# A change to a kernel

A Trainium2 kernel in raw Bass. Each change is traced through the code before it is run; then its result is given, and at the end why.

## The inputs

From the reference program:

~~~python
D_MODEL = 1024
BATCH = 1
SEQ = 1024
DEPTH = 2
DEC_BATCH = 1
DEC_SEQ = 32
PAST_LEN = 512
CHUNK = 64
Q_BLOCK = 128
D_HEAD = 64
H_A = (D_MODEL // 2) // D_HEAD
B_WIDTH = D_MODEL // 2
G_B = 4
B_CHUNK = 128
H_C = (D_MODEL // 2) // D_HEAD
KV_C = max(1, H_C // 4)
H_IDX = 4
D_IDX = 64
TOPK_MAX = 256
D_D = D_MODEL // 2
CONV_W = 3
D_FF = 4 * D_MODEL
N_EVEN = (DEPTH + 1) // 2
N_ODD = DEPTH // 2
EPS = 1e-6
NEG = -1e30
EVEN_SPLITS = (H_A * D_HEAD, H_A * D_HEAD, H_A * D_HEAD, B_WIDTH, B_WIDTH)
ODD_SPLITS = (H_C * D_HEAD, KV_C * D_HEAD, KV_C * D_HEAD, H_IDX * D_IDX, D_IDX, H_IDX, D_D, D_D, D_D)
EVEN_IN = sum(EVEN_SPLITS)
ODD_IN = sum(ODD_SPLITS)
MIX_OUT = H_A * D_HEAD + B_WIDTH
kernel_name = 'hybrid_streaming_encoder_step'
_drawn_inputs = setup_inputs
def setup_inputs(seed: int = 0) -> dict:
    key = jax.random.key(seed)
    ks = iter(jax.random.split(key, 32))
    def nrm(shape, scale=1.0):
        return jax.random.normal(next(ks), shape, jnp.float32) * scale
    def gain(shape):
        return 1.0 + 0.05 * nrm(shape)
    return {
        'x_prompt': nrm((BATCH, SEQ, D_MODEL)),
        'x_sample': nrm((DEC_BATCH, DEC_SEQ, D_MODEL)),
        'cache_a_k': nrm((N_EVEN, DEC_BATCH, PAST_LEN, H_A, D_HEAD)),
        'cache_a_v': nrm((N_EVEN, DEC_BATCH, PAST_LEN, H_A, D_HEAD)),
        'cache_c_k': nrm((N_ODD, DEC_BATCH, PAST_LEN, KV_C, D_HEAD)),
        'cache_c_v': nrm((N_ODD, DEC_BATCH, PAST_LEN, KV_C, D_HEAD)),
        'cache_c_kidx': nrm((N_ODD, DEC_BATCH, PAST_LEN, D_IDX)),
        'state_d_conv': nrm((N_ODD, DEC_BATCH, CONV_W - 1, D_D)),
        'norm_mix_g': gain((DEPTH, D_MODEL)),
        'norm_ffn_g': gain((DEPTH, D_MODEL)),
        'w_in_even': nrm((N_EVEN, D_MODEL, EVEN_IN), D_MODEL ** -0.5),
        'gq_a': gain((N_EVEN, D_HEAD)),
        'gk_a': gain((N_EVEN, D_HEAD)),
        'g_b': gain((N_EVEN, B_WIDTH)),
        'ws_b': nrm((N_EVEN, G_B, B_CHUNK, B_CHUNK), B_CHUNK ** -0.5),
        'bs_b': gain((N_EVEN, G_B, B_CHUNK)),
        'w_out_even': nrm((N_EVEN, MIX_OUT, D_MODEL), MIX_OUT ** -0.5),
        'w_in_odd': nrm((N_ODD, D_MODEL, ODD_IN), D_MODEL ** -0.5),
        'gq_c': gain((N_ODD, D_HEAD)),
        'gk_c': gain((N_ODD, D_HEAD)),
        'conv_w_d': nrm((N_ODD, CONV_W, D_D), CONV_W ** -0.5),
        'w_out_odd': nrm((N_ODD, MIX_OUT, D_MODEL), MIX_OUT ** -0.5),
        'w_ffn1': nrm((DEPTH, D_MODEL, D_FF), D_MODEL ** -0.5),
        'w_ffn2': nrm((DEPTH, D_FF, D_MODEL), D_FF ** -0.5),
    }
def setup_inputs(seed=0):
    import zlib
    import numpy as np
    out = dict(_drawn_inputs(seed))
    spreads = {}
    factors = {'gq_a': 4.208, 'gq_c': 8.0}
    for name, (base, spread) in spreads.items():
        noise = np.random.default_rng([zlib.crc32(name.encode()), seed]).standard_normal(out[name].shape)
        drawn = base * np.exp(spread * noise) if base else spread * noise
        out[name] = __import__('jax').numpy.asarray(drawn.astype(out[name].dtype))
    for name, factor in factors.items():
        out[name] = (out[name] * factor).astype(out[name].dtype)
    return out
~~~

## The kernel

This version passes the check below. Parts that the changes do not touch are left out, as marked.

~~~python
from contextlib import ExitStack
import concourse.bass as bass
from concourse import mybir
F32 = mybir.dt.float32
F32R = mybir.dt.float32r
BF16 = mybir.dt.bfloat16
U32 = mybir.dt.uint32
I32 = mybir.dt.int32
ALU = mybir.AluOpType
ACT = mybir.ActivationFunctionType
P = 128
D = 1024
KT = D // P
TP, TS = 1024, 32
NT = TP + TS
NTT = 9
NCH, CH = 3, NT // 3
FF = 4096
PAST = 512
PT = PAST // P
# ... lines 21 to 26 stand in the diff
UN = 2048
EVEN_IN = 2560
ODD_IN = 2628
EQ, EK, EV, EU, EVB = 0, 4, 8, 12, 16
OQ, OK, OV, OQI, OKI, OB, OC, OH = 0, 4, 5, 6, 8, 9, 13, 17
NZ = 21
ODD_UNITS = [(768, 256), (1024, 68), (0, 256), (256, 256), (512, 256),
             (1092, 256), (1348, 256), (1604, 256), (1860, 256), (2116, 256), (2372, 256)]
U_EIN, U_EOUT, U_F0, U_OIN, U_OOUT, U_F1, U_END = 0, 10, 14, 46, 57, 61, 93
J_N0 = 0
# ... lines 37 to 51 stand in the diff
SCORE0 = [0, 0, 0] + [sum(P * (b + 1) for b in range(2, n)) for n in range(3, 9)]
SC_S = sum(P * (b + 1) for b in range(2, 8))
def tok(i):
    return i * P, (P if i < 8 else TS)
def build_encoder(nc, dram):
    ctx = ExitStack()
    with ctx:
        base = (nc.sbuf_base + 31) // 32 * 32
        def at(name, offset, shape, dtype=F32):
            return nc.alloc_sbuf_tensor_at(name, shape, dtype, offset=base + offset)
        def sem(name):
            return ctx.enter_context(nc.semaphore(name))
        ZB = NT * 4
        o_z = 0
        o_h = o_z + NZ * ZB
        o_w = o_h + 2 * KT * ZB
        o_e = o_w + 6 * UN * 4
# ... lines 69 to 80 stand in the diff
        rstd = at("rstd", o_e, [P, NT])
        ident = at("ident", o_f, [P, P])
        ones = at("ones", o_f + 512, [P, P])
        spread = at("spread", o_f + 1024, [P, P])
        gv = at("gv", o_f + 1536, [P, 64])
        eps = at("eps", o_f + 1792, [P, 1])
        wi = at("wi", o_f + 1824, [P, NTT, 4])
        bs_ = at("bs_", o_f + 1984, [P, 8, 8])
        heads = at("heads", o_f + 2304, [P, 32])
        G_MIX, G_FFN, G_QA, G_KA, G_VB, G_QC, G_KC, G_CW = 0, 16, 32, 33, 34, 38, 39, 40
        vtok = at("vtok", o_h, [P, NTT, 512])
        vbtok = at("vbtok", o_h + 18432, [P, NTT, 512])
# ... lines 93 to 102 stand in the diff
        tri = at("tri", o_e + 4224, [P, P])
        ctri = at("ctri", o_e + 4736, [P, P])
        dneg = at("dneg", o_e + 5248, [P, P])
        wsb = at("wsb", o_e + 5760, [P, 4, P])
        wsT = at("wsT", o_e + 7808, [P, 4, P])
        bsr = at("bsr", o_e + 9856, [1, 512])
        score = at("score", o_e, [P, SC_S + PAST + TS])
        PS = ctx.enter_context(nc.psum_tensor("PS", [P, 8, 512], F32))
        def psz(j):
            s = 3 * (j % 2)
            return PS[:, s:s + 3, 0:CH]
        def tri3(a):
            return a.rearrange("p (c n) -> p c n", c=NCH)
        spill = nc.dram_tensor("x_spill", [P, KT * NT], F32).ap()
        w_stage = [sem("w_stage0"), sem("w_stage1")]
        w_hi_done = sem("w_hi_done")
        w_split = sem("w_split")
        job_done = sem("job_done")
        set_free = [sem("set_free0"), sem("set_free1")]
        consts = sem("consts")
        vecs = sem("vecs")
        x_in = [sem(f"x_in{i}") for i in range(NTT)]
# ... lines 125 to 132 stand in the diff
        spilled = sem("spilled")
# ... lines 134 to 140 stand in the diff
        out_dma = sem("out_dma")
        act_step = sem("act_step")
# ... lines 143 to 145 left out
        class Chain:
            def __init__(self, eng, s):
                self.eng, self.s, self.n, self.loop = eng, s, 0, 0
            def link(self, ins):
                self.mark(ins)
                self.sync()
# ... lines 152 to 161 left out
        def evacuated(eng, j, dj2=0):
            eng.wait_ge(set_free[j % 2], j // 2 + 1 + dj2)
# ... lines 164 to 166 left out
        def gemm_tile(pe, j, slot, nk, wcol, wstep, m, rhs, dj2=0, h0=None):
            if j >= 2:
                pe.wait_ge(set_free[j % 2], j // 2 + dj2)
            out = psz(j)
            for k in range(nk):
                if h0 is not None:
                    pe.wait_ge(h_ready, h0 + k + 1)
                for n, (a, b) in enumerate(((0, 0), (0, 1), (1, 0))):
                    lhs = w_sp[:, slot, a, k * wstep + wcol:k * wstep + wcol + m]
                    for c in range(NCH):
# ... lines 177 to 193 stand in the diff
                for m in range(KT):
                    gemm_tile(pe, j + m, u % 2, 2, m * P, D, P, lambda k, b: hid[:, c % 2, k, b, :], dj2)
            with pe.Fori(0, 7) as i:
                for c in range(2):
# ... lines 198 to 226 stand in the diff
            def down(c, dj2=0, dj=0):
                j = j0 + 2 + 10 * c + (2 if c < 15 else 0)
                for m in range(KT):
                    dve.wait_ge(job_done, j + m + 1 + dj)
                    dve.tensor_tensor(tri3(xT[:, m, :]), psz(j + m), tri3(xT[:, m, :]),
                                      ALU.add).then_inc(set_free[(j + m) % 2], 1)
            up(0)
            with dve.Fori(0, 7) as i:
                for c in (0, 1):
                    up(c + 1, dj2=i * 10, dj=i * 20, dt=i * 4)
                    down(c, dj2=i * 10, dj=i * 20)
            up(15)
            down(14)
            down(15)
        def x_tile_ready(eng, n, m):
            if n == 0:
                eng.wait_ge(xT_ready, NTT)
# ... lines 244 to 264 stand in the diff
            if j >= 2:
                pe.wait_ge(set_free[j % 2], j // 2)
# ... lines 267 to 284 stand in the diff
            act.wait_ge(done, count)
            act.wait_ge(stored, bytes_)
            if b == 4:
                act.wait_ge(y_done, 28)
            for k, s in enumerate(slots):
                act.activation(h[:, k, 0, :], Z[:, s, :], ACT.Copy).then_inc(hi_done, 1)
            act.wait_ge(h_ready, 8 * (b + 1))
            act.dma_start(xT[:, :, :].rearrange("p k n -> p (k n)"), spill).then_inc(x_back, 16)
        def dve_mix(dve, b, slots):
            for k, s in enumerate(slots):
                dve.wait_ge(hi_done, 8 * b + k + 1)
                dve.tensor_tensor(h[:, k, 1, :], Z[:, s, :], h[:, k, 0, :].bitcast(F32),
                                  ALU.subtract).then_inc(h_ready, 1)
# ... lines 298 to 309 stand in the diff
        zr = sem("zr")
        zn = sem("zn")
        def act_znorm(act, groups, r, j0, vb=False):
            evacuated(act, j0 - 1)
            evacuated(act, j0 - 2)
            slots = [s + i for s, cnt, _ in groups for i in range(cnt)] + ([EVB + i for i in range(4)] if vb else [])
            for n, s in enumerate(slots):
                act.activation(sq[:, n, :], Z[:, s, :], ACT.Square).then_inc(zsq, 1)
            for i, (_, cnt, _) in enumerate(groups):
                act.wait_ge(job_done, j0 + i + 1)
                act.activation(tri3(sq[0:32 * cnt, r + i, :]), psz(j0 + i)[0:32 * cnt], ACT.Sqrt,
                               bias=eps[0:32 * cnt, 0:1]).then_inc(set_free[(j0 + i) % 2], 1)
            if vb:
                act.wait_ge(job_done, j0 + 3)
                act.activation(tri3(sq[:, r + 2, :]), psz(j0 + 2), ACT.Sqrt, bias=eps[:, 0:1],
                               scale=1.0 / 512).then_inc(set_free[j0 % 2], 1)
        def pe_zsums(pe, groups, r, j0, q0, vb=False):
            n = 0
            for i, (_, cnt, _) in enumerate(groups):
                j = j0 + i
                pe.wait_ge(set_free[j % 2], j // 2)
# ... lines 331 to 336 left out
                mm.then_inc(job_done, 1)
            if vb:
                j = j0 + 2
                pe.wait_ge(set_free[j % 2], j // 2)
# ... lines 341 to 357 left out
        def dve_znorm(dve, ch, groups, r, j0, vb=False):
# ... lines 359 to 375 left out
        v_turned, v_read = sem("v_turned"), sem("v_read")
# ... lines 377 to 421 left out
        def pe_spatial(pe):
            pe.wait_ge(ws_in, 32)
            pe.wait_ge(turn_rd[0], NTT)
            pe.wait_ge(turn_rd[1], NTT)
# ... lines 426 to 440 left out
        def dve_spatial(dve, ch):
# ... lines 442 to 445 left out
            for i in range(NTT):
# ... lines 447 to 449 left out
                dve.tensor_tensor(u, PS[:, i % 4, :].rearrange("p (g q) -> p g q", g=4)[:, :, 0:m], u,
                                  ALU.mult).then_inc(sg_rd, 1)
        STEPS = []
        for p_ in range(4):
            for qc_ in range(2):
                for kt_ in range(4 * qc_ + 3, -1, -1):
                    for e_ in range(2):
# ... lines 457 to 463 stand in the diff
        a_t = sem("a_t")
        a_w = sem("a_w")
        a_pv = sem("a_pv")
        a_o = sem("a_o")
        def span(s):
            p, qc, kt, e = STEPS[s]
            return max(0, kt * P - qc * QC)
        def group_of(s):
            return 2 * STEPS[s][0] + STEPS[s][1]
        def first(s):
            return STEPS[s][2] == 4 * STEPS[s][1] + 3
        def last(s):
# ... lines 476 to 500 stand in the diff
                    c0 = span(s)
                    pe.wait_ge(a_w, s + 1)
# ... lines 503 to 563 stand in the diff
        b_z = sem("b_z")
        b_na = sem("b_na")
# ... lines 566 to 577 left out
        def pe_sample_stick(pe):
            pe.wait_ge(b_in, 32)
            pe.wait_ge(a_o, 8)
# ... lines 581 to 585 left out
            for kt in range(5):
# ... lines 587 to 589 left out
                for hh in range(NH):
                    e, p = hh % 2, hh // 2
                    r = slice(64 * e, 64 * e + 64)
                    key = kpT[r, p, kt * P:(kt + 1) * P] if kt < 4 else Z[r, EK + p, TP:NT]
# ... lines 594 to 613 left out
        def dve_sample_stick(dve, ch):
# ... lines 615 to 617 left out
            for kt in range(5):
                n = P if kt < 4 else TS
                dve.wait_ge(b_z, kt + 1)
                b0 = 4 + 2 * (kt % 2)
                ch.link(dve.tensor_scalar(sz[0:n, kt, :].rearrange("p (e c) -> p e c", e=2),
                                          PS[0:n, b0:b0 + 2, 0:P], HD ** -0.5, None, ALU.mult))
                if kt == 4:
                    for hh in range(NH):
                        x = sz[0:TS, kt, hh * TS:(hh + 1) * TS]
                        ins = dve.tensor_tensor(x, x, dneg[0:TS, 0:TS], ALU.add)
# ... lines 628 to 631 left out
            for kt in range(5):
                n = P if kt < 4 else TS
                dve.wait_ge(b_l, kt + 1)
                dve.scalar_tensor_tensor(ssp[0:n, kt, :], sz[0:n, kt, :], 0.0, sl[0:n, kt, :],
                                         ALU.max, ALU.add).then_inc(b_sp, 1)
            for kt in range(5):
                n = P if kt < 4 else TS
                dve.wait_ge(b_s, kt + 1)
                dve.scalar_tensor_tensor(sw[0:n, kt, :], PS[0:n, kt, 0:SW], -1.0, sz[0:n, kt, :],
                                         ALU.mult, ALU.add).then_inc(b_t, 1)
# ... lines 642 to 644 left out
        def act_sample_stick(act, ch):
            for kt in range(5):
# ... lines 647 to 650 left out
                act.activation(x, x, ACT.Ln, bias=1.0).then_inc(b_l, 1)
# ... lines 652 to 665 left out
        sel = Z[:, 6:9, 0:D]
        cinp = r2("cinp", 45056, [P, 4, NT + 4])
        st = r2("st", 62016, [P, 4, 72])
        yc = r2("yc", 63168, [P, NT + 2])
# ... lines 670 to 675 stand in the diff
        kipt = zslot("kipt", 14, [P, PT, P])
        kic = zslot("kic", 15, [P, NTT, 68])
        reach = at("reach", o_z + 6 * ZB, [P, SC_S + PAST + TS], BF16)
        qp = at("qp", o_z + 6 * ZB, [P, 2, NH, P])
        kS = Z[:, 8, :]
        kip_in, kid_in = sem("kip_in"), sem("kid_in")
        i_tp, i_rd = sem("i_tp"), sem("i_rd")
        i_mm, i_relu, i_acc = sem("i_mm"), sem("i_relu"), sem("i_acc")
# ... lines 684 to 698 left out
        def act_z_evac(act, j0, s0, n, func):
            Zf = Z[:, :, :].rearrange("p s n -> p (s n)")
            with act.Fori(0, n // 2) as i:
                for t in range(2):
                    act.wait_ge(job_done, j0 + t + 1 + i * 2)
                    dst = Zf[:, bass.ds(i * (2 * NT) + (s0 + t) * NT, NT)]
                    act.activation(tri3(dst), psz(j0 + t), func).then_inc(set_free[(j0 + t) % 2], 1)
        def pe_odd(pe):
# ... lines 707 to 714 left out
            for i in range(NTT):
                c0, m = tok(i)
                mm = pe.transpose(PS[0:m, i // 7, (i % 7) * 68:(i % 7 + 1) * 68], Z[0:68, OKI, c0:c0 + m],
                                  ident[0:68, 0:68])
            mm.then_inc(i_tp, 1)
            pe.wait_ge(i_rd, 7)
            pe.wait_ge(kid_in, 16)
            for n in range(28):
# ... lines 723 to 741 stand in the diff
                for s in range(2):
                    gemm_in_unit(pe, U_OIN + 2 + s, J_OIN + 2 * s, du=i * 2, dj2=i * 2)
            gemm_in_unit(pe, U_OIN + 10, J_OIN + 16)
# ... lines 745 to 771 left out
            for it in range(72 + 2):
                t = it
                if t < 72:
                    b, hh = t // 8, t % 8
# ... lines 776 to 781 left out
                    b0 = 2 * (t % 2)
# ... lines 783 to 793 left out
                if 0 <= t < 72:
                    b, hh = t // 8, t % 8
# ... lines 796 to 809 left out
                if 0 <= t < 72:
                    b, hh = t // 8, t % 8
# ... lines 812 to 826 left out
                if it % 8 == 3 and it >= 8:
                    turn_out(it // 8 - 1)
            turn_out(8)
            pe.wait_ge(c_at, 9)
            pe_outproj(pe, U_OOUT, J_OOUT, 4)
# ... lines 832 to 839 stand in the diff
                bi = n // 4
                act.wait_ge(i_mm, n + 1)
                if n >= 2:
# ... lines 843 to 849 stand in the diff
                for x, bi in enumerate(ACT_BLOCKS):
                    act.wait_ge(ge_done, 4 * n + x + 1 + dn)
                    m = reach[:, SC0[bi]:SC0[bi] + SCN[bi]]
                    act.activation(m, m, ACT.Copy, accum_out=bs_[:, 2, bi:bi + 1]).then_inc(ge_sum, 1)
            Zf = Z[:, :, :].rearrange("p s n -> p (s n)")
            count(0)
            count(1)
            for a, b, s0 in ((0, 3, OQ), (3, 6, OB - 6)):
                with act.Fori(a, b) as i:
                    for t, steps in enumerate(((2, 3), (4, 5, 6))):
                        for n in steps:
                            count(n, i * 20)
                        act.wait_ge(job_done, J_OIN + t + 1 + i * 2)
                        dst = Zf[:, bass.ds(i * (2 * NT) + (s0 + t) * NT, NT)]
                        act.activation(tri3(dst), psz(J_OIN + t), ACT.Copy).then_inc(set_free[(J_OIN + t) % 2], 1)
            act_z_evac(act, J_OIN + 12, OB + 6, 6, ACT.Copy)
            act_znorm(act, O_HEADS, 5, J_ON)
            for t in range(72):
                b, hh = t // 8, t % 8
# ... lines 869 to 876 left out
        def act_pt(act, t):
# ... lines 878 to 881 left out
            if b < 8:
                n = (b + 1) * P
                act.activation(pT[:, t % 2, 0:n], banks(4, n, P), ACT.Copy).then_inc(c_pt, 1)
            else:
                act.activation(pT[0:TS, t % 2, P:P + TS], PS[0:TS, 4, P:P + TS], ACT.Copy).then_inc(act_step, 1)
                act.activation(pT[:, t % 2, 0:P], PS[:, 4, 0:P], ACT.Copy).then_inc(c_pt, 1)
        def dve_odd(dve, ch):
# ... lines 889 to 897 left out
            for n in range(28):
                bi, hh = n // 4, n % 4
# ... lines 900 to 974 left out
            dve.wait_ge(job_done, J_ON)
# ... lines 976 to 992 left out
            for t in range(72):
                b, hh = t // 8, t % 8
# ... lines 995 to 1004 left out
                dve.tensor_scalar(st[0:m, 1, t:t + 1], st[0:m, 0, t:t + 1], -1.0, None, ALU.mult).then_inc(c_m, 1)
                if t >= 8 and hh == 2:
                    dve_block_norm(dve, ch, b - 1)
                if t >= 8 and hh == 4:
                    dve_block_out(dve, b - 1)
# ... lines 1010 to 1016 stand in the diff
            dve.wait_ge(c_e, 8 * b + 8)
            r = st[0:m, 3, 8 * b:8 * b + 8]
            ch.link(dve.reciprocal(r, st[0:m, 2, 8 * b:8 * b + 8]))
            if b >= 1:
                dve.wait_ge(c_qt, b)
            dve.tensor_tensor(attq[0:m, :].rearrange("p (h d) -> p h d", h=8),
                              PS[0:m, 6, :].rearrange("p (h d) -> p h d", h=8),
                              r.unsqueeze(2).to_broadcast([m, 8, HD]), ALU.mult).then_inc(c_q, 1)
# ... lines 1025 to 1030 left out
        def pool_odd(pool):
            step = [0]
            def link(ins):
                step[0] += 1
                ins.then_inc(y_done, 1)
                pool.wait_ge(y_done, step[0])
            def queries(b):
                c0, m = tok(b)
                if b >= 2:
                    pool.wait_ge(c_l, 8 * (b - 1))
                for e in range(2):
                    pool.tensor_scalar(qp[:, b % 2, e:NH:2, 0:m], Z[:, OQ:OQ + 4, c0:c0 + m], heads[:, e:e + 1],
                                       float(HD), ALU.mult, ALU.mult).then_inc(qp_ready, 1)
# ... lines 1044 to 1119 left out
        out_vb = sem("out_vb")
# ... lines 1121 to 1188 left out
        def _(pool):
# ... lines 1190 to 1202 left out
            def last_job(u):
# ... lines 1204 to 1209 left out
                u0, j0 = (U_F0, J_F0) if u < U_OIN else (U_F1, J_F1)
# ... lines 1211 to 1216 left out
            def split(u, du=0, ds=0, dj=0):
                s = u % 2
                pool.wait_ge(w_stage[s], 16 * (u // 2 + 1) + ds)
                if u >= 2:
                    pool.wait_ge(job_done, last_job(u - 2) + 1 + dj)
                pool.tensor_tensor(w_sp[:, s, 0, :], stage[:, s, :], ones[:, 0:1].to_broadcast([P, UN]),
                                   ALU.mult).then_inc(w_hi_done, 1)
                pool.wait_ge(w_hi_done, u + 1 + du)
                pool.tensor_tensor(w_sp[:, s, 1, :], stage[:, s, :], w_sp[:, s, 0, :].bitcast(F32),
                                   ALU.subtract).then_inc(w_split, 1)
            def split_ffn(u0):
                for n in range(3):
                    split(u0 + n)
                with pool.Fori(0, NCHUNK - 2) as i:
                    for n in (3, 4):
                        split(u0 + n, du=i * 2, ds=i * 16, dj=i * 10)
                split(u0 + 31)
            pool.wait_ge(consts, CONSTS)
            split(0)
            split(1)
# ... lines 1237 to 1243 stand in the diff
                split(u)
            pool_odd(pool)
            for u in range(U_OOUT + 2, U_F1):
                split(u)
            split_ffn(U_F1)
        @block.scalar
        def _(act):
# ... lines 1251 to 1263 left out
            act.wait_ge(spilled, 16)
# ... lines 1265 to 1267 left out
            act_v_turns(act)
            read_even_turns(act, 1)
            act.preload_act_table_set("natural_log_exp_and_others")
# ... lines 1271 to 1283 stand in the diff
                               PS[0:tok(i)[1], 2 * (i % 4):2 * (i % 4) + 2, :], ACT.Copy).then_inc(y_rd[1], 1)
        @block.vector
        def _(dve):
            ch = Chain(dve, dve_step)
            ch.link(dve.memset(heads[:, :], 0.0))
# ... lines 1289 to 1302 left out
            dve_norm(dve, ch, 0)
            dve_znorm(dve, ch, E_HEADS, 12, J_EN, vb=True)
            read_even_turns(dve, 0)
            dve_spatial(dve, ch)
            dve.wait_ge(out_vb, 16)
# ... lines 1308 to 1320 stand in the diff
                                PS[0:tok(i)[1], 2 * (i % 4):2 * (i % 4) + 2, :]).then_inc(y_rd[0], 1)
        @block.tensor
        def _(pe):
            pe.wait_ge(consts, CONSTS)
            for i in range(NTT):
# ... lines 1326 to 1333 left out
            pe.wait_ge(xT_ready, NTT)
# ... lines 1335 to 1344 left out
            pe_spatial(pe)
            pe_stick(pe)
# ... lines 1347 to 1358 stand in the diff
                c0, m = tok(i)
                if i >= 4:
                    pe.wait_ge(y_rd[i % 2], (i - 4) // 2 + 1)
                for k in range(KT):
# ... lines 1363 to 1393 left out
~~~

## The check

Each version is built for the chip and then run in the instruction-level simulator with its race detector on. The run must end, and the outputs must be finite and agree with the reference within bounds. A version can fail by a data race, a semaphore race, a deadlock, NaN or inf, wrong values, a read of memory that it has not written, or a refusal by the build. The simulator fills memory that was never written with NaN and refuses most reads of bytes that still belong to an earlier tile. The race detector takes semaphore waits and drains, with what follows from them, as order. Queue order serves between TensorE's matmuls and transposes, except in the row-tile case below; on another engine it does not order a compute instruction's write after an earlier compute instruction's read, whatever the distance. It also counts as data races, when nothing orders them, two engines on one PSUM bank and 32-partition quadrant, reads included; two matmuls from different row tiles of one tiling mode into one bank and quadrant; and two Pool instructions in which different Q7 cores both read or both write the same 16 partitions, the cores being counted from each operand's start partition. A wait on an engine's compute instruction covers its earlier compute instructions. Most reads of SBUF or PSUM bytes last written under another tensor's name are refused, padding included.

## Change 1, to the kernel above

~~~diff
--- before.py
+++ after.py
@@ -21,6 +21,7 @@
 HD = 64
 NH = 8
 EPS = 1e-6
+SPMAX = 20.0
 NEG = -1e30
 BIG = 1e30
 QC = 512
@@ -37,15 +38,13 @@
 J_EIN = 1
 J_EN = 21
 J_EOUT = J_EN + 11
-J_N1 = J_EOUT + 8
-J_F0 = J_N1 + 1
+J_F0 = J_EOUT + 8
 J_N2 = J_F0 + 160
 J_OI = J_N2 + 1
 J_OIN = J_OI + 3
 J_ON = J_OIN + 18
 J_OOUT = J_ON + 7
-J_N3 = J_OOUT + 8
-J_F1 = J_N3 + 1
+J_F1 = J_OOUT + 8
 NCHUNK = FF // 256
 TOPK = 256
 TOPK_S = (PAST + TS) // 4
@@ -69,12 +68,13 @@
         o_f = o_e + (SC_S + PAST + TS) * 4
         Z = at("Z", o_z, [P, NZ, NT])
         xT = at("xT", o_z, [P, KT, NT])
-        hid = at("hid", o_z + KT * ZB, [P, 2, 2, 2, NT], F32R)
+        hid = at("hid", o_h + 4 * ZB, [P, 2, 2, 2, NT], F32R)
         hnf = at("hnf", o_z + KT * ZB, [P, 2, NT])
-        rbuf = at("rbuf", o_z + 16 * ZB, [P, 2, NT])
+        rbuf = at("rbuf", o_h + 12 * ZB, [P, 2, NT])
+        hz = at("hz", o_z + KT * ZB, [P, 6, 2, NT], F32R)
+        sqt = at("sqt", o_z + 20 * ZB, [P, NT])
         h = at("h", o_h, [P, KT, 2, NT], F32R)
         sq = at("sq", o_h, [P, 16, NT])
-        sqx = at("sqx", o_z + 10 * ZB, [P, KT, NT])
         stage = at("stage", o_w, [P, 2, UN])
         w_sp = at("w_sp", o_w + 2 * UN * 4, [P, 2, 2, UN], F32R)
         xtok = at("xtok", o_h, [P, NTT, D])
@@ -93,10 +93,13 @@
         ktok = at("ktok", o_z + 16 * ZB, [P, NTT, 512])
         abuf = at("abuf", o_h + 18432, [P, 9, QC])
         abuf2 = at("abuf2", o_h + 61440, [P, 3, QC])
-        zs = [abuf[:, i, :] for i in range(4)]
-        sp = [abuf[:, 4 + i, :] for i in range(3)]
-        lb = [abuf[:, 7 + i, :] for i in range(2)]
-        wb = [abuf2[:, i, :] for i in range(3)]
+        spr = at("spr", o_h + 18432, [P, 4, 2, QC], F32R)
+        pair = [at(f"pair{i}", o, [P, 2, QC]) for i, o in enumerate((o_e + 13952, o_z + 20 * ZB, o_e + 5760))]
+        zs = [abuf2[:, 0, :], abuf2[:, 1, :], abuf2[:, 2, :], abuf[:, 8, :], pair[0][:, 0, :], pair[0][:, 1, :]]
+        sp = [pair[1][:, 0, :], pair[1][:, 1, :], pair[2][:, 0, :], pair[2][:, 1, :]]
+        tri_r, ctri_r, ident_r, dneg_r = (at(n, o_e + 11904 + 512 * i, [P, P], F32R)
+                                          for i, n in enumerate(("tri_r", "ctri_r", "ident_r", "dneg_r")))
+        qpa = at("qpa", o_z + EV * ZB, [P, 2, 2, NT])
         kpt = at("kpt", o_h + 36864, [P, PT, 512])
         kpT = at("kpT", o_h + 45056, [P, 4, PAST])
         vpt = at("vpt", o_h + 53248, [P, PT, 512])
@@ -125,8 +128,9 @@
         x_tp = sem("x_tp")
         xT_ready = sem("xT_ready")
         sq_done = sem("sq_done")
+        ss_add = sem("ss_add")
+        ss_done = sem("ss_done")
         rt_done = sem("rt_done")
-        rs_done = sem("rs_done")
         hf_done = sem("hf_done")
         hi_done = sem("hi_done")
         h_ready = sem("h_ready")
@@ -134,7 +138,6 @@
         x_back = sem("x_back")
         z_done = sem("z_done")
         o_added = sem("o_added")
-        r_done = sem("r_done")
         s_done = sem("s_done")
         hhi_done = sem("hhi_done")
         hid_ready = sem("hid_ready")
@@ -177,17 +180,25 @@
                         mm = pe.matmul(out[0:m, c, :], lhs, rhs(k, b)[:, c * CH:(c + 1) * CH],
                                        start=(k == 0 and n == 0), stop=(k == nk - 1 and n == 2))
             mm.then_inc(job_done, 1)
-        def gemm_in_unit(pe, u, j, widths=(P, P), du=0, dj2=0, h0=None):
+        def ffn_h(k, b):
+            return hz[:, k, b, :] if k < 6 else h[:, k - 6, b, :]
+        def gemm_in_unit(pe, u, j, widths=(P, P), du=0, dj2=0, h0=None, rhs=lambda k, b: h[:, k, b, :]):
             pe.wait_ge(w_split, u + 1 + du)
             for t, m in enumerate(widths):
-                gemm_tile(pe, j + t, u % 2, KT, t * P, 256, m, lambda k, b: h[:, k, b, :], dj2,
+                gemm_tile(pe, j + t, u % 2, KT, t * P, 256, m, rhs, dj2,
                           h0 if t == 0 else None)
-        def pe_ffn(pe, u0, j0, blkh, c0):
-            gemm_in_unit(pe, u0, j0, h0=8 * blkh)
+        def pe_ffn(pe, u0, j0, blkh, c0, times):
+            pe.wait_ge(w_split, u0 + 1)
+            gemm_tile(pe, j0, u0 % 2, KT, 0, 256, P, ffn_h, h0=8 * blkh)
+            pe.wait_ge(ss_add, 7 * times)
+            for out, c, n in SS_OUT:
+                mm = pe.matmul(out, ones[:, :], rstd[:, c:c + n], start=True, stop=True, skip_group_check=True)
+            mm.then_inc(ss_done, 1)
+            gemm_tile(pe, j0 + 1, u0 % 2, KT, P, 256, P, ffn_h)
             def chunk(c, first_up=True, du=0, dj2=0, dh=0):
                 u, j = u0 + 2 * c + 1, j0 + 2 + 10 * c
                 if first_up:
-                    gemm_in_unit(pe, u, j, du=du, dj2=dj2)
+                    gemm_in_unit(pe, u, j, du=du, dj2=dj2, rhs=ffn_h)
                     u, j = u + 1, j + 2
                 pe.wait_ge(w_split, u + 1 + du)
                 pe.wait_ge(hid_ready, c0 + 2 * c + 2 + dh)
@@ -198,29 +209,37 @@
                     chunk(c, du=i * 4, dj2=i * 10, dh=i * 4)
             chunk(14)
             chunk(15, first_up=False)
-        def act_ffn(act, ch, j0, c0):
+        SS_OUT = [(PS[:, 6, :], 0, 512), (PS[:, 7, :], 512, 512), (PS[:, 5, 400:400 + TS], TP, TS)]
+        def act_ffn(act, ch, j0, c0, times):
+            act.wait_ge(ss_done, times)
+            act.activation(rstd[:, 0:TP].rearrange("p (b n) -> p b n", b=2), PS[:, 6:8, :], ACT.Sqrt,
+                           bias=eps[:, 0:1], scale=1.0 / D)
+            act.activation(rstd[:, TP:NT], SS_OUT[2][0], ACT.Sqrt, bias=eps[:, 0:1],
+                           scale=1.0 / D).then_inc(rt_done, 1)
+            def up(c, dj2=0, dt=0):
+                j = j0 if c == 0 else j0 + 2 + 10 * (c - 1)
+                for t in range(2):
+                    n = c0 + 2 * c + t
+                    evacuated(act, j + t, dj2)
+                    x = rbuf[:, t, :]
+                    act.activation(x, x, ACT.Square).then_inc(s_done, 1)
+                    act.wait_ge(s_done, n + 1 + dt)
+                    act.activation(hid[:, c % 2, t, 0, :], x, ACT.Copy).then_inc(hhi_done, 1)
+            up(0)
+            with act.Fori(0, 7) as i:
+                for c in (1, 2):
+                    up(c, dj2=i * 10, dt=i * 4)
+            up(15)
+        def dve_ffn(dve, ch, j0, c0, times):
+            dve.wait_ge(rt_done, times)
+            ch.link(dve.reciprocal(rstd[:, :], rstd[:, :]))
             def up(c, dj2=0, dj=0, dt=0):
                 j = j0 if c == 0 else j0 + 2 + 10 * (c - 1)
                 for t in range(2):
                     n = c0 + 2 * c + t
-                    act.wait_ge(job_done, j + t + 1 + dj)
-                    if n >= 2:
-                        act.wait_ge(hid_ready, n - 1 + dt)
-                    act.activation(tri3(rbuf[:, t, :]), psz(j + t), ACT.Relu).then_inc(set_free[(j + t) % 2], 1)
-                    act.wait_ge(s_done, n + 1 + dt)
-                    act.activation(hid[:, c % 2, t, 0, :], rbuf[:, t, :], ACT.Copy).then_inc(hhi_done, 1)
-            up(0)
-            with act.Fori(0, 7) as i:
-                for c in (1, 2):
-                    up(c, dj2=i * 10, dj=i * 20, dt=i * 4)
-            up(15)
-        def dve_ffn(dve, ch, j0, c0):
-            def up(c, dj2=0, dj=0, dt=0):
-                j = j0 if c == 0 else j0 + 2 + 10 * (c - 1)
-                for t in range(2):
-                    n = c0 + 2 * c + t
-                    evacuated(dve, j + t, dj2)
-                    dve.tensor_tensor(rbuf[:, t, :], rbuf[:, t, :], rbuf[:, t, :], ALU.mult).then_inc(s_done, 1)
+                    dve.wait_ge(job_done, j + t + 1 + dj)
+                    dve.scalar_tensor_tensor(tri3(rbuf[:, t, :]), psz(j + t), 0.0, tri3(rstd[:, :]), ALU.max,
+                                             ALU.mult).then_inc(set_free[(j + t) % 2], 1)
                     dve.wait_ge(hhi_done, n + 1 + dt)
                     dve.tensor_tensor(hid[:, c % 2, t, 1, :], rbuf[:, t, :], hid[:, c % 2, t, 0, :].bitcast(F32),
                                       ALU.subtract).then_inc(hid_ready, 1)
@@ -244,21 +263,47 @@
             else:
                 evacuated(eng, {1: J_EOUT, 2: J_F0 + 152, 3: J_OOUT, 4: J_F1 + 152}[n] + m)
         NBLK = [0, 2, 3, 5]
-        NJOB = [J_N0, J_N1, J_N2, J_N3]
-        def sq_of(n):
-            return sqx if n % 2 else sq
+        NJOB = {0: J_N0, 2: J_N2}
+        GAIN = [G_MIX, G_FFN, G_MIX + 8, G_FFN + 8]
+        def act_pre_ffn(act, n):
+            for k in range(KT):
+                x_tile_ready(act, n, k)
+                if k == 0:
+                    act.activation(rstd[:, :], xT[:, 0, :], ACT.Square).then_inc(sq_done, 1)
+                else:
+                    if k >= 2:
+                        act.wait_ge(ss_add, 7 * (n // 2) + k - 1)
+                    act.activation(sqt[:, :], xT[:, k, :], ACT.Square).then_inc(sq_done, 1)
+                if k == 6:
+                    act.wait_ge(job_done, {1: J_F0, 3: J_F1}[n])
+                g = GAIN[n] + k
+                act.activation(ffn_h(k, 0), xT[:, k, :], ACT.Copy, scale=gv[:, g:g + 1]).then_inc(hi_done, 1)
+        def dve_pre_ffn(dve, n, j0):
+            dve.wait_ge(x_back, 16 * (n // 2 + 1))
+            for k in range(KT):
+                dve.wait_ge(job_done, j0 + k + 1)
+                dve.tensor_tensor(tri3(xT[:, k, :]), psz(j0 + k), tri3(xT[:, k, :]),
+                                  ALU.add).then_inc(set_free[(j0 + k) % 2], 1)
+                g = GAIN[n] + k
+                dve.wait_ge(hi_done, 8 * NBLK[n] + k + 1)
+                dve.scalar_tensor_tensor(ffn_h(k, 1), xT[:, k, :], gv[:, g:g + 1], ffn_h(k, 0).bitcast(F32),
+                                         ALU.mult, ALU.subtract).then_inc(h_ready, 1)
+                dve.wait_ge(sq_done, 8 * n + k + 1)
+                if k >= 1:
+                    if k >= 2:
+                        dve.wait_ge(ss_add, 7 * (n // 2) + k - 1)
+                    dve.tensor_tensor(rstd[:, :], rstd[:, :], sqt[:, :], ALU.add).then_inc(ss_add, 1)
         def act_norm(act, n):
             for k in range(KT):
                 x_tile_ready(act, n, k)
-                act.activation(sq_of(n)[:, k, :], xT[:, k, :], ACT.Square).then_inc(sq_done, 1)
-            if n in (0, 2):
-                act.dma_start(spill, xT[:, :, :].rearrange("p k n -> p (k n)")).then_inc(spilled, 16)
+                act.activation(sq[:, k, :], xT[:, k, :], ACT.Square).then_inc(sq_done, 1)
+            act.dma_start(spill, xT[:, :, :].rearrange("p k n -> p (k n)")).then_inc(spilled, 16)
             j = NJOB[n]
             act.wait_ge(job_done, j + 1)
             act.activation(tri3(rstd[:, :]), psz(j), ACT.Sqrt, bias=eps[:, 0:1],
                            scale=1.0 / D).then_inc(set_free[j % 2], 1)
             for k in range(KT):
-                act.wait_ge(hf_done, 8 * n + k + 1)
+                act.wait_ge(hf_done, 4 * n + k + 1)
                 act.activation(h[:, k, 0, :], hnf[:, k % 2, :], ACT.Copy).then_inc(hi_done, 1)
         def pe_norm(pe, n):
             j = NJOB[n]
@@ -267,18 +312,18 @@
             for k in range(KT):
                 pe.wait_ge(sq_done, 8 * n + k + 1)
                 for c in range(NCH):
-                    mm = pe.matmul(psz(j)[:, c, :], ones[:, :], sq_of(n)[:, k, c * CH:(c + 1) * CH],
+                    mm = pe.matmul(psz(j)[:, c, :], ones[:, :], sq[:, k, c * CH:(c + 1) * CH],
                                    start=(k == 0), stop=(k == KT - 1))
             mm.then_inc(job_done, 1)
         def dve_norm(dve, ch, n):
             evacuated(dve, NJOB[n])
             ch.link(dve.reciprocal(rstd[:, :], rstd[:, :]))
-            g0 = [G_MIX, G_FFN, G_MIX + 8, G_FFN + 8][n]
+            g0 = GAIN[n]
             for k in range(KT):
                 dve.scalar_tensor_tensor(hnf[:, k % 2, :], xT[:, k, :], gv[:, g0 + k:g0 + k + 1], rstd[:, :],
                                          ALU.mult, ALU.mult).then_inc(hf_done, 1)
                 dve.wait_ge(hi_done, 8 * NBLK[n] + k + 1)
-                dve.wait_ge(hf_done, 8 * n + k + 1)
+                dve.wait_ge(hf_done, 4 * n + k + 1)
                 dve.tensor_tensor(h[:, k, 1, :], hnf[:, k % 2, :], h[:, k, 0, :].bitcast(F32),
                                   ALU.subtract).then_inc(h_ready, 1)
         def act_mix(act, b, slots, done, count, stored, bytes_):
@@ -298,12 +343,6 @@
         def pe_outproj(pe, u0, j0, b):
             for s in range(4):
                 gemm_in_unit(pe, u0 + s, j0 + 2 * s, h0=8 * b if s == 0 else None)
-        def dve_outproj(dve, j0, times):
-            dve.wait_ge(x_back, 16 * times)
-            for m in range(KT):
-                dve.wait_ge(job_done, j0 + m + 1)
-                dve.tensor_tensor(tri3(xT[:, m, :]), psz(j0 + m), tri3(xT[:, m, :]),
-                                  ALU.add).then_inc(set_free[(j0 + m) % 2], 1)
         E_HEADS = [(EQ, 4, G_QA), (EK, 4, G_KA)]
         O_HEADS = [(OQ, 4, G_QC), (OK, 1, G_KC)]
         zsq = sem("zsq")
@@ -457,7 +496,12 @@
                         STEPS.append((p_, qc_, kt_, e_))
         NS = len(STEPS)
         a_z = sem("a_z")
-        a_na = sem("a_na")
+        a_c = sem("a_c")
+        a_q = sem("a_q")
+        a_zc = sem("a_zc")
+        a_min = sem("a_min")
+        a_hi = sem("a_hi")
+        a_lo = sem("a_lo")
         a_l = sem("a_l")
         a_sp = sem("a_sp")
         a_s = sem("a_s")
@@ -476,25 +520,35 @@
             return STEPS[s][2] == 0
         def pe_stick(pe):
             pe.wait_ge(sg_rd, NTT)
-            for it in range(NS + 3):
+            pe.wait_ge(a_c, 4)
+            for it in range(NS + 4):
                 if it < NS:
                     p, qc, kt, e = STEPS[it]
-                    if it >= 3:
-                        pe.wait_ge(a_na, it - 2)
+                    if it >= 4:
+                        pe.wait_ge(a_zc, it - 3)
+                    if it % 24 == 0:
+                        pe.wait_ge(a_q, 2 * p + 2)
                     c0 = span(it)
-                    pe.matmul(PS[:, it % 3, c0:QC], Z[64 * e:64 * e + 64, EK + p, kt * P:(kt + 1) * P],
-                              Z[64 * e:64 * e + 64, EQ + p, qc * QC + c0:(qc + 1) * QC],
-                              start=True, stop=True).then_inc(a_z, 1)
-                s = it - 2
+                    z = PS[:, it % 4, :]
+                    mm = pe.matmul(z[:, c0:QC], Z[:, EK + p, kt * P:(kt + 1) * P],
+                                   qpa[:, p % 2, e, qc * QC + c0:(qc + 1) * QC],
+                                   start=True, stop=True, skip_group_check=True)
+                    if kt >= 4 * qc:
+                        mm = pe.matmul(z[:, c0:c0 + P], ident_r[:, :], dneg_r[:, :], start=False, stop=True,
+                                       skip_group_check=True)
+                    mm.then_inc(a_z, 1)
+                s = it - 3
                 if 0 <= s < NS:
                     p, qc, kt, e = STEPS[s]
-                    pe.wait_ge(a_sp, s + 1)
+                    pe.wait_ge(a_lo, s + 1)
                     if s >= 2:
                         pe.wait_ge(a_t, s - 1)
                     c0 = span(s)
-                    pe.matmul(PS[:, 3 + e, c0:QC], tri[:, :], sp[s % 3][:, c0:QC], start=first(s), stop=True,
-                              skip_group_check=True).then_inc(a_s, 1)
-                s = it - 3
+                    for i in range(2):
+                        mm = pe.matmul(PS[:, 4 + e, c0:QC], tri_r[:, :], spr[:, s % 4, i, c0:QC],
+                                       start=(first(s) and i == 0), stop=True, skip_group_check=True)
+                    mm.then_inc(a_s, 1)
+                s = it - 4
                 if 0 <= s < NS:
                     p, qc, kt, e = STEPS[s]
                     g = group_of(s)
@@ -503,61 +557,87 @@
                     if first(s) and g >= 2:
                         pe.wait_ge(a_o, g - 1)
                     if not last(s):
-                        pe.matmul(PS[:, 3 + e, c0:QC], ctri[:, :], sp[s % 3][:, c0:QC], start=False, stop=True,
-                                  skip_group_check=True)
+                        for i in range(2):
+                            pe.matmul(PS[:, 4 + e, c0:QC], ctri_r[:, :], spr[:, s % 4, i, c0:QC], start=False,
+                                      stop=True, skip_group_check=True)
                     h0 = (2 * p + e) * HD
-                    pe.matmul(PS[64 * e:64 * e + 64, 5 + g % 2, c0:QC], vtok[:, kt, h0:h0 + HD],
-                              wb[s % 3][:, c0:QC], start=first(s), stop=last(s),
+                    pe.matmul(PS[64 * e:64 * e + 64, 6 + g % 2, c0:QC], vtok[:, kt, h0:h0 + HD],
+                              zs[s % 6][:, c0:QC], start=first(s), stop=last(s),
                               skip_group_check=True).then_inc(a_pv, 1)
         def dve_stick(dve, ch):
-            for it in range(NS + 3):
+            for x, y in ((tri_r, tri), (ctri_r, ctri), (ident_r, ident), (dneg_r, dneg)):
+                dve.tensor_copy(x[:, :], y[:, :]).then_inc(a_c, 1)
+            for it in range(NS + 4):
                 if it < NS:
-                    p, qc, kt, e = STEPS[it]
                     c0 = span(it)
                     dve.wait_ge(a_z, it + 1)
-                    z = zs[it % 4]
-                    ch.link(dve.tensor_scalar(z[:, c0:QC], PS[:, it % 3, c0:QC], HD ** -0.5, None, ALU.mult))
-                    if kt >= 4 * qc:
-                        ch.link(dve.tensor_tensor(z[:, c0:c0 + P], z[:, c0:c0 + P], dneg[:, :], ALU.add))
-                    dve.scalar_tensor_tensor(lb[it % 2][:, c0:QC], z[:, c0:QC], -1.0, z[:, c0:QC], ALU.mult,
-                                             ALU.min).then_inc(a_na, 1)
+                    z = zs[it % 6][:, c0:QC]
+                    if it >= 6:
+                        dve.wait_ge(a_pv, it - 5)
+                    dve.tensor_copy(z, PS[:, it % 4, c0:QC]).then_inc(a_zc, 1)
+                    dve.wait_ge(a_zc, it + 1)
+                    if it >= 4:
+                        dve.wait_ge(a_lo, it - 3)
+                    dve.tensor_scalar(sp[it % 4][:, c0:QC], z, SPMAX, None, ALU.min).then_inc(a_min, 1)
                 s = it - 1
                 if 0 <= s < NS:
                     c0 = span(s)
                     dve.wait_ge(a_l, s + 1)
-                    if s >= 3:
-                        dve.wait_ge(a_pv, s - 2)
-                    dve.scalar_tensor_tensor(sp[s % 3][:, c0:QC], zs[s % 4][:, c0:QC], 0.0, lb[s % 2][:, c0:QC],
-                                             ALU.max, ALU.add).then_inc(a_sp, 1)
-                s = it - 2
+                    x = sp[s % 4][:, c0:QC]
+                    dve.tensor_tensor(x, zs[s % 6][:, c0:QC], x, ALU.max).then_inc(a_sp, 1)
+                s = it - 3
                 if 0 <= s < NS:
                     c0 = span(s)
-                    e = STEPS[s][3]
                     dve.wait_ge(a_s, s + 1)
-                    if s >= 3:
-                        dve.wait_ge(a_pv, s - 2)
-                    dve.scalar_tensor_tensor(wb[s % 3][:, c0:QC], PS[:, 3 + e, c0:QC], -1.0,
-                                             zs[s % 4][:, c0:QC], ALU.mult, ALU.add).then_inc(a_t, 1)
-                s = it - 3
+                    z = zs[s % 6][:, c0:QC]
+                    dve.scalar_tensor_tensor(z, PS[:, 4 + STEPS[s][3], c0:QC], -1.0, z,
+                                             ALU.mult, ALU.add).then_inc(a_t, 1)
+                s = it - 4
                 if 0 <= s < NS and last(s) and STEPS[s][3] == 1:
                     p, qc, kt, e = STEPS[s]
                     g = group_of(s)
                     dve.wait_ge(a_pv, s + 1)
-                    dve.tensor_copy(Z[:, EQ + p, qc * QC:(qc + 1) * QC], PS[:, 5 + g % 2, :]).then_inc(a_o, 1)
+                    dve.tensor_copy(Z[:, EQ + p, qc * QC:(qc + 1) * QC], PS[:, 6 + g % 2, :]).then_inc(a_o, 1)
         def act_stick(act, ch):
-            for it in range(NS + 3):
+            for it in range(NS + 4):
                 if it < NS:
                     c0 = span(it)
-                    act.wait_ge(a_na, it + 1)
-                    x = lb[it % 2][:, c0:QC]
+                    act.wait_ge(a_min, it + 1)
+                    x = sp[it % 4][:, c0:QC]
                     ch.link(act.activation(x, x, ACT.Exp))
                     act.activation(x, x, ACT.Ln, bias=1.0).then_inc(a_l, 1)
-                s = it - 2
+                s = it - 3
                 if 0 <= s < NS:
                     c0 = span(s)
                     act.wait_ge(a_t, s + 1)
-                    x = wb[s % 3][:, c0:QC]
+                    x = zs[s % 6][:, c0:QC]
                     act.activation(x, x, ACT.Exp).then_inc(a_w, 1)
+                s = it - 1
+                if 0 <= s < NS:
+                    c0 = span(s)
+                    act.wait_ge(a_sp, s + 1)
+                    if s >= 4:
+                        act.wait_ge(a_pv, s - 3)
+                    act.activation(spr[:, s % 4, 0, c0:QC], sp[s % 4][:, c0:QC], ACT.Copy).then_inc(a_hi, 1)
+        def pool_stick(pool):
+            def queries(p):
+                for e in range(2):
+                    pool.tensor_scalar(qpa[:, p % 2, e, 0:TP], Z[:, EQ + p, 0:TP], heads[:, e:e + 1],
+                                       HD * HD ** -0.5, ALU.mult, ALU.mult).then_inc(a_q, 1)
+            evacuated(pool, J_EOUT - 1)
+            evacuated(pool, J_EOUT - 2)
+            pool.wait_ge(v_read, NTT)
+            queries(0)
+            queries(1)
+            pool.wait_ge(out_vb, 16)
+            for s in range(NS):
+                c0 = span(s)
+                if s in (24, 48):
+                    pool.wait_ge(a_z, s)
+                    queries(s // 24 + 1)
+                pool.wait_ge(a_hi, s + 1)
+                pool.tensor_tensor(spr[:, s % 4, 1, c0:QC], sp[s % 4][:, c0:QC],
+                                   spr[:, s % 4, 0, c0:QC].bitcast(F32), ALU.subtract).then_inc(a_lo, 1)
         b_in = sem("b_in")
         b_kt = sem("b_kt")
         b_kr = sem("b_kr")
@@ -670,6 +750,7 @@
         ytap = at("ytap", o_z + OC * ZB, [P, NT + 2])
         zslot = lambda name, s, shape: at(name, o_z + s * ZB, shape)
         rl = [zslot("rl0", 9, [P, D]), zslot("rl1", 10, [P, D])]
+        qiP = zslot("qiP", 16, [P, 4, NT])
         kiD = zslot("kiD", 11, [P, NT])
         kipT = zslot("kipT", 12, [P, PAST])
         kitok = zslot("kitok", 13, [P, NTT, HD])
@@ -723,19 +804,17 @@
                 bi, hh = n // 4, n % 4
                 if n >= 4:
                     pe.wait_ge(i_relu, n - 3)
-                r = slice(64 * (hh % 2), 64 * (hh % 2) + 64)
-                key = Z[0:64, OKI, :] if hh % 2 == 0 else kiD[64:128, :]
                 b0 = 2 * (n % 4)
                 if bi < 6:
                     b = bi + 2
-                    q = Z[r, OQI + hh // 2, b * P:(b + 1) * P]
+                    q = qiP[:, hh, b * P:(b + 1) * P]
                     for c in range(0, SCN[bi], 512):
                         w = min(512, SCN[bi] - c)
-                        mm = pe.matmul(PS[:, b0 + c // 512, 0:w], q, key[:, c:c + w], start=True, stop=True)
+                        mm = pe.matmul(PS[:, b0 + c // 512, 0:w], q, kiD[:, c:c + w], start=True, stop=True)
                 else:
-                    q = Z[r, OQI + hh // 2, TP:NT]
-                    pe.matmul(PS[0:TS, b0, :], q, kipT[r, :], start=True, stop=True)
-                    mm = pe.matmul(PS[0:TS, b0 + 1, 0:TS], q, key[:, TP:NT], start=True, stop=True)
+                    q = qiP[:, hh, TP:NT]
+                    pe.matmul(PS[0:TS, b0, :], q, kipT[:, :], start=True, stop=True)
+                    mm = pe.matmul(PS[0:TS, b0 + 1, 0:TS], q, kiD[:, TP:NT], start=True, stop=True)
                 mm.then_inc(i_mm, 1)
             pe.wait_ge(i_relu, 28)
             with pe.Fori(0, 4) as i:
@@ -832,8 +911,11 @@
         def act_odd(act, ch):
             for t in range(2):
                 act.wait_ge(job_done, J_OI + t + 1)
-                act.activation(tri3(Z[:, OQI + t, :]), psz(J_OI + t), ACT.Copy).then_inc(set_free[(J_OI + t) % 2], 1)
+                act.activation(tri3(qiP[:, 2 * t, :]), psz(J_OI + t), ACT.Copy, scale=heads[:, 0:1])
+                act.activation(tri3(qiP[:, 2 * t + 1, :]), psz(J_OI + t), ACT.Copy,
+                               scale=heads[:, 1:2]).then_inc(set_free[(J_OI + t) % 2], 1)
             act.wait_ge(job_done, J_OI + 3)
+            act.activation(tri3(kiD[0:64, :]), psz(J_OI + 2)[0:64], ACT.Copy)
             act.activation(tri3(Z[0:68, OKI, :]), psz(J_OI + 2)[0:68], ACT.Copy)\
                .then_inc(set_free[(J_OI + 2) % 2], 1)
             for n in range(28):
@@ -843,7 +925,7 @@
                     act.wait_ge(i_acc, n - 1)
                 m = ROWS[bi]
                 act.activation(rl[n % 2][0:m, 0:SCN[bi]], banks(2 * (n % 4), SCN[bi], m), ACT.Relu,
-                               scale=HD ** -0.5).then_inc(i_relu, 1)
+                               scale=HD * HD ** -0.5).then_inc(i_relu, 1)
             act.wait_ge(i_acc, 28)
             act.wait_ge(ki_out, 32)
             def count(n, dn=0):
@@ -1010,7 +1092,7 @@
             dve_block_norm(dve, ch, 8)
             dve_block_out(dve, 8)
             dve_mix(dve, 4, [0, 1, 2, 3, 9, 10, 11, 12])
-            dve_outproj(dve, J_OOUT, 2)
+            dve_pre_ffn(dve, 3, J_OOUT)
         def dve_block_norm(dve, ch, b):
             m = P if b < 8 else TS
             dve.wait_ge(c_pv, 8 * b + 8)
@@ -1237,7 +1319,10 @@
             with pool.Fori(0, 4) as i:
                 for u in (2, 3):
                     split(u, du=i * 2, ds=i * 16, dj=i * 4)
-            for u in range(U_EOUT, U_F0):
+            for u in range(U_EOUT, U_EOUT + 2):
+                split(u)
+            pool_stick(pool)
+            for u in range(U_EOUT + 2, U_F0):
                 split(u)
             split_ffn(U_F0)
             for u in range(U_OIN, U_OOUT + 2):
@@ -1271,13 +1356,13 @@
             act_stick(act, ch)
             act_sample_stick(act, ch)
             act_mix(act, 1, [0, 1, 2, 3, 12, 13, 14, 15], att_a, 1, out_v, 32)
-            act_norm(act, 1)
-            act_ffn(act, ch, J_F0, 0)
+            act_pre_ffn(act, 1)
+            act_ffn(act, ch, J_F0, 0, 1)
             act_norm(act, 2)
             act.wait_ge(spilled, 32)
             act_odd(act, ch)
-            act_norm(act, 3)
-            act_ffn(act, ch, J_F1, 32)
+            act_pre_ffn(act, 3)
+            act_ffn(act, ch, J_F1, 32, 2)
             for i in range(1, NTT, 2):
                 act.wait_ge(y_tp, i + 1)
                 act.activation(xtok[0:tok(i)[1], i, :].rearrange("p (b n) -> p b n", b=2),
@@ -1308,13 +1393,11 @@
             dve_stick(dve, ch)
             dve_sample_stick(dve, ch)
             dve_mix(dve, 1, [0, 1, 2, 3, 12, 13, 14, 15])
-            dve_outproj(dve, J_EOUT, 1)
-            dve_norm(dve, ch, 1)
-            dve_ffn(dve, ch, J_F0, 0)
+            dve_pre_ffn(dve, 1, J_EOUT)
+            dve_ffn(dve, ch, J_F0, 0, 1)
             dve_norm(dve, ch, 2)
             dve_odd(dve, ch)
-            dve_norm(dve, ch, 3)
-            dve_ffn(dve, ch, J_F1, 32)
+            dve_ffn(dve, ch, J_F1, 32, 2)
             for i in range(0, NTT, 2):
                 dve.wait_ge(y_tp, i + 1)
                 dve.tensor_copy(xtok[0:tok(i)[1], i, :].rearrange("p (b n) -> p b n", b=2),
@@ -1347,12 +1430,10 @@
             pe_sample_stick(pe)
             pe.wait_ge(att_a, 1)
             pe_outproj(pe, U_EOUT, J_EOUT, 1)
-            pe_norm(pe, 1)
-            pe_ffn(pe, U_F0, J_F0, 2, 0)
+            pe_ffn(pe, U_F0, J_F0, 2, 0, 1)
             pe_norm(pe, 2)
             pe_odd(pe)
-            pe_norm(pe, 3)
-            pe_ffn(pe, U_F1, J_F1, 5, 32)
+            pe_ffn(pe, U_F1, J_F1, 5, 32, 2)
             for m in range(KT):
                 x_tile_ready(pe, 4, m)
             for i in range(NTT):
~~~

### Trace

1. The diff, hunk by hunk:
- SPMAX is added; jobs J_N1 and J_N3 go, so J_F0 = J_EOUT + 8 and J_F1 = J_OOUT + 8.
- `hid` and `rbuf` move to o_h; `hz` (slots 8 to 19) and `sqt` (slot 20) are new, `sqx` goes.
- Stick buffers: `spr`, `pair`, six `zs`, four `sp`, the F32R constants, `qpa`.
- Semaphores `ss_add`, `ss_done`, `a_c`, `a_q`, `a_zc`, `a_min`, `a_hi`, `a_lo`; `rs_done`, `r_done`, `a_na` go.
- The FFN: `pe_ffn`, `act_ffn`, `dve_ffn` apply rstd at Relu; `SS_OUT` in banks 6, 7 and 5.
- `act_pre_ffn` and `dve_pre_ffn` replace norms 1 and 3 and `dve_outproj`; `hf_done` counts 4*n.
- Stick loops have four lags and z banks 0-3, s 4-5, o 6-7; `pool_stick` is new.
- Odd: `qiP` masked queries, `kiD` on both halves, scale HD * HD ** -0.5.
- Call sites follow.

2. Job numbers. J_EIN = 1, J_EN = 21, J_EOUT = 21 + 11 = 32, J_F0 = 40, J_N2 = 200, J_OI = 201, J_OIN = 204, J_ON = 222, J_OOUT = 229, J_F1 = 237. With `s = 3 * (j % 2)`, job 40 uses banks 0-2 and job 41 banks 3-5; job 237 uses banks 3-5 and 238 banks 0-2. The two FFNs therefore start on different parities. Before the change both started odd (41 and 239).

3. Space. SC_S = 128 * 33 = 4224, so o_e holds 4768 * 4 = 19072 bytes. The F32R constants fill 11904 to 13952 and `pair[0]` 13952 to 18048. `pair[2]` covers 5760 to 9856, the bytes of wsb and wsT. `spr` is 16384 bytes, ending at o_h + 34816, exactly where `abuf[:, 8, :]` begins. `abuf2` ends at 67584 = 16 ZB. All these fit.

4. Are wsT and vbtok still in use when the stick writes over them? The vector queue runs `dve_spatial` and `dve.wait_ge(out_vb, 16)` first. The spatial products are read behind their matmuls. The scalar engine's first `spr` write waits `a_sp`, which follows that same vector wait. Pool has its own `out_vb` wait. `pair[1]` also covers the tail of `ktok` (16 ZB + 18432 bytes reaches 1536 bytes into slot 20); its store lies in lines left out, so that order is not judged.

5. Stick ring. Step it = 0 puts z in bank 0. At it = 4 the PE waits `a_zc` 1, so the copy out of bank 0 is done. Vector reuses `zs[0]` at it = 6 after `a_pv` 1. `sp[0]` is rewritten at it = 4 after `a_lo` 1, which follows `a_hi` 1. `spr[0]` is rewritten at s = 4 after `a_pv` 1, and the step's ctri matmuls precede that one on the queue. At it = 99, s = 95 is last. These slots are ordered.

6. Does Pool starve the PE? NS = 4 * 24 = 96. it = 24 needs `a_q` 4, given by queries(0) and (1). it = 48 needs 6, from Pool s = 24 after `a_z` 24, which the PE reached long before. `qpa[:, 0]` is rewritten only then, when all reads of p = 0 are complete. No cycle appears.

7. `act_pre_ffn`/`dve_pre_ffn`, n = 1. k = 0: vector adds job 32 into xT and frees it; scalar squares into `rstd`, copies to `hz`, raises `hi_done`; vector reads xT behind `hi_done`, which carries its own add. k = 1: `sqt` is written, vector adds it, `ss_add` = 1. k = 2: scalar waits `ss_add` 1 before rewriting `sqt`. k = 6: scalar waits `job_done` 40, i.e. job 39; the PE gets there because job 39 needs only job 37's release, at vector k = 5. k = 7 makes `ss_add` 7. No deadlock, and `h[:, 0:2]` is written after the last out-projection read.

8. `hid` at o_h + 4 ZB clears `h[:, 0:2]` (0 to 4 ZB), and `rbuf` lies at 12 ZB. Norm 2's `sq[4..7]` reuses hid[0], last read by chunk 14, whose down jobs precede job 152 in order. Chunk 15 uses hid[1] at 8 to 12 ZB. This reuse holds.

9. The sum of squares in the first FFN. `pe_ffn` issues job 40, waits `ss_add` 7, writes `SS_OUT`, and the last target is `PS[:, 5, 400:400 + TS]`, bank 5. Was job 39, in banks 3-5, evacuated? Vector frees it at k = 7 ahead of `ss_add` 7, so that write is ordered.

10. The read of it: scalar does `act.wait_ge(ss_done, times)`, a Sqrt over banks 6-7, then `act.activation(rstd[:, TP:NT], SS_OUT[2][0], ACT.Sqrt, ...)` from bank 5, all 128 partitions, raising `rt_done`. Meanwhile the PE goes on to `gemm_tile(pe, j0 + 1, u0 % 2, KT, P, 256, P, ffn_h)`: job 41, `psz(41)` = banks 3, 4, 5. Its third matmul (k = 0, n = 0, c = 2) already writes bank 5.

11. Does anything hold job 41 until that Sqrt has read bank 5? `gemm_tile` waits `set_free[1]` >= 41 // 2 = 20. Odd jobs 1 to 39 give exactly 20, the last from vector k = 7, before `ss_add` 7. `h0` is None here, so there is no `h_ready` wait, and the `w_split` wait was taken before job 40. `rt_done` is awaited only by vector. So nothing orders the PE's writes of bank 5 against the scalar read of bank 5.

12. Columns differ (0:352 against 400:432), but this does not save it. The Trainium skill's PSUM page says a different address in the same bank and quadrant still collides, and TensorE writing against ScalarE reading is among the pairs that raise the error. The overlap is also likely in time: the scalar engine first reads 1024 columns of banks 6-7, while job 41 streams 72 matmuls, a third of them into bank 5.

13. The second FFN: job 237 is in banks 3-5 and complete ahead of `SS_OUT` on the queue; job 238 uses banks 0-2. Job 239 needs `set_free[1]` from vector's release of 237, after `rt_done`. `start=True` there clears bits, not data. That instance is clean, so only the flipped parity of J_F0 exposes the fault.

14. Odd queries: `qiP` slots 16-19 are written by scalar from psz before the set is released; `kiD[0:64]` is read only in the matmuls. With `float(HD)` used likewise in `queries`, the heads entries look like 1/64; their definition is not printed.

15. Weighing: the stick and the buffer moves close on printed waits, apart from the unprinted ktok store. The bank 5 conflict between job 41 and the Sqrt is unordered on every schedule. The forecast is a data race at the start of the first FFN, reported as a PSUM bank conflict between TensorE and ScalarE.

Verdict before the run: it fails with a data race (chance of passing: 4 in 100).

### Result

The version failed with a data race.

~~~text
PsumBankConflict: PSUM bank conflict (core 0): Activation READ(PS) and the earlier PE WRITE(PS) both use PSUM bank 5, partitions 0-31, and nothing orders them: the earlier instruction is PE instruction #3141 and engine Activation is only synchronized with PE instructions through #3123.
Prior Instruction I-8264 :  PE Matmult out=[dt.float32@PS_set+2560:[[4096, 128], [1, 352]]] in=[dt.float32r@hz_54_set+2816:[[12672, 128], [1, 352]], dt.float32r@w_sp_59_set+2432:[[8192, 128], [1, 128]]] start_tensor_calc=False stop_tensor_calc=False tile_size=(128, 128) tile_position=(0, 0) 
Current Instruction I-1995 : ACT Activation out=[dt.float32@rstd_61_set+1024:[[1056, 128], [1, 32]]] in=[dt.float32@PS_set+2960:[[4096, 128], [1, 32]], dt.float32@eps_66_set:[[1, 128], [1, 1]], 0.0009765625, 0] func=ActivationFunctionType.Sqrt  update:S[rt_done]++1
~~~

## Trying a fix

Steps 9 to 12 already found it: PE instruction #3141 is job 41's matmul at `PS_set+2560`, bank 5, columns 0:352, and I-1995 is the Sqrt reading `PS_set+2960`, columns 400:432. Activation knows PE only through #3123. A repair must give the 32 columns a bank that job `j0 + 1` leaves alone.

~~~diff
--- before.py
+++ after.py
@@ -192,5 +192,5 @@
             gemm_tile(pe, j0, u0 % 2, KT, 0, 256, P, ffn_h, h0=8 * blkh)
             pe.wait_ge(ss_add, 7 * times)
-            for out, c, n in SS_OUT:
+            for out, c, n in ss_out(j0):
                 mm = pe.matmul(out, ones[:, :], rstd[:, c:c + n], start=True, stop=True, skip_group_check=True)
             mm.then_inc(ss_done, 1)
@@ -210,10 +210,12 @@
             chunk(14)
             chunk(15, first_up=False)
-        SS_OUT = [(PS[:, 6, :], 0, 512), (PS[:, 7, :], 512, 512), (PS[:, 5, 400:400 + TS], TP, TS)]
+        def ss_out(j0):
+            return [(PS[:, 6, :], 0, 512), (PS[:, 7, :], 512, 512),
+                    (PS[:, 3 * (j0 % 2) + 2, 400:400 + TS], TP, TS)]
         def act_ffn(act, ch, j0, c0, times):
             act.wait_ge(ss_done, times)
             act.activation(rstd[:, 0:TP].rearrange("p (b n) -> p b n", b=2), PS[:, 6:8, :], ACT.Sqrt,
                            bias=eps[:, 0:1], scale=1.0 / D)
-            act.activation(rstd[:, TP:NT], SS_OUT[2][0], ACT.Sqrt, bias=eps[:, 0:1],
+            act.activation(rstd[:, TP:NT], ss_out(j0)[2][0], ACT.Sqrt, bias=eps[:, 0:1],
                            scale=1.0 / D).then_inc(rt_done, 1)
             def up(c, dj2=0, dt=0):
~~~

For j0 = 40 the columns move to bank 2, behind job 40 on the PE queue. Job 42, the next writer there, waits for vector's release of job 40, which follows `rt_done`. Vector's own read follows it too. For j0 = 237 the bank stays 5. `start=True` clears bits, not job 40's data. No count or space changes. The risk left is a hidden fault or wrong values in the rest of the first FFN, the odd layer or the second FFN. Chance of passing: 80 in 100.

The patched version passed the check.

The run confirms the move of the 32-token sum to bank 2 in the first FFN; the second keeps bank 5 (not run on a chip). The patch cures the fault. It adds no wait and gives up nothing. "A repair must give the 32 columns a bank that job `j0 + 1` leaves alone" is too strong: a PE wait for `rt_done` at `times` before job `j0 + 1` would also order the pair.

## Why change 1 failed

The deciding rule is the check's bank and quadrant rule; the Trainium skill's page "PSUM — Partial Sum Buffer" says the same, and disjoint columns still collide. Before the change the norm's sum was a job of its own: the Sqrt out of `psz(j)` raised `set_free`, and the next job in those banks waited for it.

A chip is harmed too when the two overlap: TensorE write against ScalarE read raises `PSUM_COLLISION` and corrupts the read (not run).

The trace in hindsight. The forecast was right. Step 11 decided it: `set_free[1]` reaches 20 from the odd jobs 1 to 39 before job 41, and nothing makes the PE await the Sqrt. The matmul that the message names is job 41's 18th, where step 10 pointed to the third; both write bank 5.

One number is wrong: the "job 152" of step 8 is J_F0 + 152, that is job 192, since chunk 14's down jobs are 184 to 191. The order that step 8 claims stands. Steps 9 to 12 hold.

Recounted: NS = 96, 72 matmuls per tile with 24 into bank 5, `spr` of 16384 bytes, J_F1 = 237.

Step 4 left the `ktok` store to lines not printed, and step 14 guessed the `heads` entries. The repair touches neither and the patched version passed, which settles both for the check. Step 13's finding that the second FFN is clean was not reached by the failing run. The patched version keeps bank 5 there and passed, which bears it out.

To carry over. When a small result is parked in spare columns of a PSUM bank, check that every access to that bank and quadrant by another engine than the reader is ordered against the read, directly or through other waits. When job numbers shift, recompute which bank set each job lands in.
